# Expert pass loop: the token gather for each pass moved to the head of its own trip on the Tensor, Scalar and Vector engines

A Trainium2 kernel in raw Bass, reviewed for correctness before it was run.

## The reference

~~~python
import jax, jax.numpy as jnp
from jax import lax
import numpy as np
D_MODEL = 1024
BATCH = 1
SEQ = 256
DEPTH = 2
CHUNK = 64
N_META = 16
POOL_WINDOWS = (2, 4, 8, 16)
N_POOL_GROUPS = len(POOL_WINDOWS)
POOL_GROUP = D_MODEL // N_POOL_GROUPS
CONV_WIDTH = 3
D_FF = 7 * D_MODEL // 2
N_EXPERTS = 8
TOP_K = 2
EPS = 1e-6
N_POOL_LAYERS = (DEPTH + 1) // 2
N_CONV_LAYERS = DEPTH // 2
kernel_name = "hybrid_pool_shortconv_moe_encoder"
def rms_norm(x, g):
    xf = x.astype(jnp.float32)
    y = xf * lax.rsqrt(jnp.mean(xf * xf, axis=-1, keepdims=True) + EPS)
    return (y * g.astype(jnp.float32)).astype(x.dtype)
def pool_mixer(h, w_grp, scale):
    T = h.shape[1]
    hf = h.astype(jnp.float32)
    cs = jnp.cumsum(hf, axis=1)
    pos = jnp.arange(1, T + 1, dtype=jnp.float32)[:, None]
    outs = []
    for g, w in enumerate(POOL_WINDOWS):
        sl = slice(g * POOL_GROUP, (g + 1) * POOL_GROUP)
        c = cs[..., sl]
        lower = jnp.pad(c, ((0, 0), (w, 0), (0, 0)))[:, :T]
        mean = (c - lower) / jnp.minimum(pos, float(w))
        d = (mean - hf[..., sl]).astype(h.dtype)
        outs.append(jnp.einsum('btc,cd->btd', d, w_grp[g]))
    return jnp.concatenate(outs, axis=-1) * scale
def conv_mixer(h, w_in, conv_k, w_out):
    bcv = jnp.einsum('btd,de->bte', h, w_in)
    b, c, v = jnp.split(bcv, 3, axis=-1)
    u = c * v
    y = lax.conv_general_dilated(
        u, conv_k[:, None, :], window_strides=(1,), padding=[(CONV_WIDTH - 1, 0)],
        dimension_numbers=('NWC', 'WIO', 'NWC'), feature_group_count=u.shape[-1])
    return jnp.einsum('btd,de->bte', b * y, w_out)
def swiglu(h, w_gate, w_up, w_down):
    a = jnp.einsum('btd,df->btf', h, w_gate)
    u = jnp.einsum('btd,df->btf', h, w_up)
    return jnp.einsum('btf,fd->btd', jax.nn.silu(a) * u, w_down)
def moe_swiglu(h, router, w_gate, w_up, w_down):
    logits = jnp.einsum('btd,de->bte', h, router).astype(jnp.float32)
    top_v, top_i = lax.top_k(logits, TOP_K)
    top_w = jax.nn.softmax(top_v, axis=-1)
    gates = jnp.sum(jax.nn.one_hot(top_i, N_EXPERTS, dtype=jnp.float32) * top_w[..., None], axis=-2)
    gates = gates.astype(h.dtype)
    out = jnp.zeros_like(h)
    for e in range(N_EXPERTS):
        out = out + gates[..., e:e + 1] * swiglu(h, w_gate[e], w_up[e], w_down[e])
    return out
def setup_inputs(seed: int = 0) -> dict:
    key = jax.random.key(seed)
    ks = jax.random.split(key, 20)
    D, F, E, G, Dg = D_MODEL, D_FF, N_EXPERTS, N_POOL_GROUPS, POOL_GROUP
    Lp, Lc = N_POOL_LAYERS, N_CONV_LAYERS
    nrm = lambda k, s, sc: jax.random.normal(k, s, jnp.float32) * sc
    gain = lambda k, s: 1.0 + 0.05 * jax.random.normal(k, s, jnp.float32)
    return {
        "x": nrm(ks[0], (BATCH, SEQ, D), 1.0),
        "meta_tokens": nrm(ks[1], (N_META, D), 1.0),
        "pool_norm": gain(ks[2], (Lp, D)),
        "pool_w": nrm(ks[3], (Lp, G, Dg, Dg), Dg ** -0.5),
        "pool_scale": gain(ks[4], (Lp, D)),
        "dense_norm": gain(ks[5], (Lp, D)),
        "dense_w_gate": nrm(ks[6], (Lp, D, F), D ** -0.5),
        "dense_w_up": nrm(ks[7], (Lp, D, F), D ** -0.5),
        "dense_w_down": nrm(ks[8], (Lp, F, D), F ** -0.5),
        "conv_norm": gain(ks[9], (Lc, D)),
        "conv_w_in": nrm(ks[10], (Lc, D, 3 * D), D ** -0.5),
        "conv_kernel": nrm(ks[11], (Lc, CONV_WIDTH, D), CONV_WIDTH ** -0.5),
        "conv_w_out": nrm(ks[12], (Lc, D, D), D ** -0.5),
        "moe_norm": gain(ks[13], (Lc, D)),
        "moe_router": nrm(ks[14], (Lc, D, E), D ** -0.5),
        "moe_w_gate": nrm(ks[15], (Lc, E, D, F), D ** -0.5),
        "moe_w_up": nrm(ks[16], (Lc, E, D, F), D ** -0.5),
        "moe_w_down": nrm(ks[17], (Lc, E, F, D), F ** -0.5),
        "final_norm": gain(ks[18], (D,)),
    }
def reference(x, meta_tokens, pool_norm, pool_w, pool_scale, dense_norm, dense_w_gate, dense_w_up,
              dense_w_down, conv_norm, conv_w_in, conv_kernel, conv_w_out, moe_norm, moe_router,
              moe_w_gate, moe_w_up, moe_w_down, final_norm):
    B = x.shape[0]
    meta = jnp.broadcast_to(meta_tokens[None].astype(x.dtype), (B, N_META, x.shape[-1]))
    h = jnp.concatenate([meta, x], axis=1)
    for i in range(DEPTH):
        j = i // 2
        if i % 2 == 0:
            h = h + pool_mixer(rms_norm(h, pool_norm[j]), pool_w[j], pool_scale[j])
            h = h + swiglu(rms_norm(h, dense_norm[j]), dense_w_gate[j], dense_w_up[j], dense_w_down[j])
        else:
            h = h + conv_mixer(rms_norm(h, conv_norm[j]), conv_w_in[j], conv_kernel[j], conv_w_out[j])
            h = h + moe_swiglu(rms_norm(h, moe_norm[j]), moe_router[j], moe_w_gate[j], moe_w_up[j],
                               moe_w_down[j])
    out = rms_norm(h, final_norm)
    return out[:, N_META:]
_drawn_inputs = setup_inputs
def setup_inputs(seed=0):
    import zlib
    import numpy as np
    out = dict(_drawn_inputs(seed))
    spreads = {}
    factors = {}
    for name, (base, spread) in spreads.items():
        noise = np.random.default_rng([zlib.crc32(name.encode()), seed]).standard_normal(out[name].shape)
        drawn = base * np.exp(spread * noise) if base else spread * noise
        out[name] = __import__('jax').numpy.asarray(drawn.astype(out[name].dtype))
    for name, factor in factors.items():
        out[name] = (out[name] * factor).astype(out[name].dtype)
    return out
~~~

## The kernel before

This version passed the check below.

Parts that the change does not touch are left out, as marked.

~~~python
from contextlib import ExitStack
import concourse.bass as bass
from concourse import mybir
ACT = mybir.ActivationFunctionType
ALU = mybir.AluOpType
AX_X = mybir.AxisListType.X
F32 = mybir.dt.float32
F32R = mybir.dt.float32r
I32 = mybir.dt.int32
U32 = mybir.dt.uint32
P = 128
def build_encoder(nc, x, meta_tokens, pool_norm, pool_w, pool_scale, dense_norm, dense_w_gate,
                  dense_w_up, dense_w_down, conv_norm, conv_w_in, conv_kernel, conv_w_out,
                  moe_norm, moe_router, moe_w_gate, moe_w_up, moe_w_down, final_norm, out):
    SEQ, D = x.shape[1], x.shape[2]
    N_META = meta_tokens.shape[0]
    T = SEQ + N_META
    F = dense_w_gate.shape[2]
    E = moe_router.shape[2]
    TAPS = conv_kernel.shape[1]
    GROUPS, GW = pool_w.shape[1], pool_w.shape[2]
    WINDOWS = (2, 4, 8, 16)
    EPS = 1e-6
    KD = D // P
    KF = F // P
    NS = SEQ + TAPS - 1
    OLD = T - NS
    TT = SEQ // P
    STEPS = F // 512
    assert (KD, TT, GW, GROUPS, E, KF, STEPS, TAPS) == (8, 2, 256, 4, 8, 28, 7, 3)
    RING = 7
    GRAN, SUB = 2048, 1024
    G_GU = 1
    G_DN = G_GU + 2 * KF // 2
    G_CI = G_DN + KF // 2
    G_CO = G_CI + 3 * D // 256
    G_MOE = G_CO + D // 256
    PASS_G = 6 * STEPS
    PASS_S = 2 * PASS_G
    Q_MOE = 2 * G_MOE
    LEAD = 4
    M_LEAD = 6
    N_BANDS = 3 * len(WINDOWS) + 6
    BEHIND = 5
    assert PASS_S % RING == 0 and KF % RING == 0
    SPARE = 3
    ring_order = [(G_MOE + i) % RING for i in range(RING)]
# ... lines 48 to 51 left out
    def expert_granule(q):
        ahead, r = divmod(q - 2 * G_MOE, PASS_S)
        return r // 2, ahead
    with ExitStack() as ctx:
        def sem(name):
            return ctx.enter_context(nc.semaphore(name))
# ... lines 58 to 65 left out
        A_RAW, A_HI, A_LO = region(RING * GRAN * 4), region(RING * SUB * 4), region(RING * SUB * 4)
        A_AH, A_AL = region(KF * NS * 4), region(KF * NS * 4)
        A_NH, A_NL = region(KD * NS * 4), region(KD * NS * 4)
        A_XN, A_X = region(KD * T * 4), region(KD * T * 4)
# ... lines 70 to 74 left out
        X = place("X", A_X, [P, KD, T], F32)
# ... lines 76 to 84 left out
        band = place("band", A_AH, [P, len(WINDOWS) + 1, T], F32)
        hn_hi = place("hn_hi", A_AH, [P, TT, D], F32R)
        hn_lo = place("hn_lo", A_AL, [P, TT, D], F32R)
        xg_hi = place("xg_hi", A_AH + 8192, [P, KD, P], F32R)
        xg_lo = place("xg_lo", A_AL + 8192, [P, KD, P], F32R)
# ... lines 90 to 125 left out
        ps = ctx.enter_context(nc.psum_tensor("ps", [P, 8, 512], F32))
        TURNS = ((0, 0), (1, 0), (0, 1), (1, 1))
        RT_BANK, HT_BANK = (0, 1, 4, 5), (2, 3, 0, 1)
        PN, PS, DN, CN, MN, CK = 0, KD, 2 * KD, 3 * KD, 4 * KD, 5 * KD
# ... lines 130 to 145 left out
        arena_zero, rT_ready, racc_done, hnT_ready, hn_hi_done, hn_lo_done = (
            sem("arena_zero"), sem("rT_ready"), sem("racc_done"), sem("hnT_ready"), sem("hn_hi_done"), sem("hn_lo_done"))
        xg_done, lg_ready, mask_done, pos_ready, dlog, elog, route_done = (
            sem("xg_done"), sem("lg_ready"), sem("mask_done"), sem("pos_ready"), sem("dlog"),
            sem("elog"), sem("route_done"))
        t_ready, gath_ready, comb_ready, pt_ready = (
            sem("t_ready"), sem("gath_ready"),
            sem("comb_ready"), sem("pt_ready"))
        silu_done, mul_done, mTh_done, mTl_done, yh_done, yl_done = (
            sem("silu_done"), sem("mul_done"), sem("mTh_done"), sem("mTl_done"), sem("yh_done"), sem("yl_done"))
        xgh_done, xgl_done, pT_done, gs_done, pick_done, comb_added = (
            sem("xgh_done"), sem("xgl_done"), sem("pT_done"), sem("gs_done"), sem("pick_done"), sem("comb_added"))
        rn_done, gates_done, count_ready = sem("rn_done"), sem("gates_done"), sem("count_ready")
        ss_fin, rt_fin, o_done = sem("ss_fin"), sem("rt_fin"), sem("o_done")
# ... lines 160 to 174 left out
        def turn_after(s):
            return 12 * s + 11 if s < STEPS - 1 else PASS_S - 5
        block = ctx.enter_context(nc.Block())
        @block.sync
        def _(sp):
# ... lines 180 to 182 left out
            sp.dma_start(tok[0:T - 2 * P, 2, :], x[0, 2 * P - N_META:SEQ, :]).then_inc(tok_in[2], 16)
            def load(g, turns, src, dst_pat, **sizes):
                if g >= RING or not isinstance(turns, int):
                    sp.wait_ge(lo_done, 2 * (g - RING) + 2 + 2 * RING * turns)
                fill(g % RING, src, dst_pat, **sizes)
            def fill(slot, src, dst_pat, **sizes):
                sp.dma_start(raw[slot][:, :].rearrange(dst_pat, **sizes), src).then_inc(raw_full[slot], 16)
            def slot_free(j, t):
                slot = expert_slot[j]
                before_j = [i for i in range(j) if expert_slot[i] == slot]
                if before_j:
                    sp.wait_ge(lo_done, Q_MOE + 2 * before_j[-1] + 2 + PASS_S * t)
                elif not isinstance(t, int):
                    last = [i for i in range(PASS_G) if expert_slot[i] == slot][-1]
                    sp.wait_ge(lo_done, Q_MOE + 2 * last + 2 - PASS_S + PASS_S * t)
                elif slot < RING:
                    sp.wait_ge(lo_done, 2 * (G_MOE + j - RING) + 2)
# ... lines 200 to 253 left out
            expert(0)
            sp.wait_ge(route_done, 1)
            n_pass = sp.value_load(npass[0:1, 0:1], min_val=E, max_val=2 * E)
            with sp.Fori(1, n_pass) as t:
# ... lines 258 to 266 left out
        def _(pool):
# ... lines 268 to 285 left out
            for i, w in enumerate(windows):
                banded(pool.memset(band[:, i, :], 1.0 / w))
            assert WINDOWS[-1] == OLD + 2 and WINDOWS[-2] <= OLD
            pool.wait_ge(bands, made[0])
            banded(pool.memset(band[:, wide, OLD:OLD + 1], 1.0 / (OLD + 1)))
# ... lines 291 to 310 left out
        def _(act):
            act.sem_inc(silu_done, 1)
            act.sem_inc(pT_done, 1)
            prm_src = [(pool_norm, 1), (pool_scale, 1), (dense_norm, 1), (conv_norm, 1), (moe_norm, 1)]
            row = 0
            for src, _ in prm_src:
                act.dma_start(param_rows[row:row + KD, :], src[0].rearrange("(c p) -> c p", p=P)).then_inc(prm_in, 16)
                row += KD
            act.dma_start(param_rows[row:row + TAPS * KD, :],
# ... lines 320 to 399 left out
            while q < Q_MOE:
                hi(q)
                q += 1
            def residual_out(i):
                tt, h = TURNS[i]
                act.wait_ge(rT_ready, i + 1)
                nc.scalar.activation(racc[:, tt, 512 * h:512 * h + 512], ps[:, RT_BANK[i], :],
                                     ACT.Copy).then_inc(racc_done, 1)
            for i in range(KD // 2):
                for c in (2 * i, 2 * i + 1):
                    act.wait_ge(x_new, 2 * KD + c + 1)
                    nc.scalar.activation(xn_sq[:, c, :], X[:, c, N_META:T], ACT.Square).then_inc(sq_done, 1)
                if i < M_LEAD // 2:
                    hi(q)
                    hi(q + 1)
                    q += 2
            residual_out(0)
            residual_out(1)
            act.wait_ge(ss_ready, 3)
            nc.scalar.activation(rstd, ps[:, 7, 0:TT], ACT.Sqrt, bias=eps, scale=1.0 / D).then_inc(rt_done, 1)
            act.wait_ge(rn_done, 1)
            for i, (tt, h) in enumerate(TURNS):
                act.wait_ge(hnT_ready, i + 1)
                nc.scalar.activation(hn_hi[:, tt, 512 * h:512 * h + 512], ps[:, HT_BANK[i], :],
                                     ACT.Copy, scale=rstd[:, tt:tt + 1]).then_inc(hn_hi_done, 1)
            residual_out(2)
            residual_out(3)
            act.wait_ge(dlog, 1)
            nc.scalar.activation(gw[:, 1, :], gw[:, 0, :], ACT.Exp).then_inc(elog, 1)
            nc.scalar.activation(warm[:, 0:1], eps, ACT.Silu)
            act.wait_ge(hnT_ready, 2 * TT)
            act.dma_start(gfin[:, :], final_norm.rearrange("(a d) -> a d", a=1).to_broadcast([P, D])).then_inc(gfin_in, 16)
            def gathered(t):
                act.wait_ge(gath_ready, 3 * t + 1)
                nc.scalar.activation(xg_hi[:, :, :], ps[:, 6:8, :], ACT.Copy).then_inc(xgh_done, 1)
            def y_high(t):
                act.wait_ge(sub_done, Q_MOE + PASS_S * (t + 1))
                act.wait_ge(gs_done, 1 + t + 1)
                for h in range(2):
                    nc.scalar.activation(y_hi[:, 512 * h:512 * h + 512], ps[:, 4 + h, :], ACT.Copy,
                                         scale=slot_gate).then_inc(yh_done, 1)
            gathered(0)
            act.wait_ge(route_done, 1)
            n_pass = act.value_load(npass[0:1, 0:1], min_val=E, max_val=2 * E)
            with act.Fori(0, n_pass) as t:
                turns = t * (PASS_S // (2 * RING))
                for r in range(M_LEAD, PASS_S + M_LEAD):
                    for s in range(STEPS):
                        if r == up_step(s) + 4 + BEHIND:
                            act.wait_ge(sub_done, Q_MOE + PASS_S * t + up_step(s) + 4)
                            act.wait_ge(mul_done, 1 + STEPS * t + s)
                            nc.scalar.activation(silu_m[:, :], ps[:, 0, :], ACT.Silu).then_inc(silu_done, 1)
                        if r == turn_after(s) + 1 + (BEHIND if s < STEPS - 1 else 3):
                            act.wait_ge(t_ready, STEPS * t + s + 1)
                            nc.scalar.activation(mT_hi[:, :, :], ps[:, 2, :], ACT.Copy).then_inc(mTh_done, 1)
                    if r == up_end(2) + 1 + BEHIND:
                        act.wait_ge(pt_ready, t + 1)
                        nc.scalar.activation(pickT[:, :, :], ps[:, 3, 0:TT * P], ACT.Copy).then_inc(pT_done, 1)
                    if r == PASS_S + 3:
                        gathered(t + 1)
                    if r == PASS_S + 4:
                        y_high(t)
                    hi(Q_MOE + r, turns, t)
            nc.scalar.activation(warm[:, 1:2], eps, ACT.Sqrt)
            for tt in range(TT):
                act.wait_ge(comb_added, TT * n_pass + tt + 1)
                nc.scalar.activation(junk[:, :], racc[:, tt, :], ACT.Square, accum_out=ssum[:, tt:tt + 1]).then_inc(ss_fin, 1)
                act.wait_ge(ss_fin, tt + 1)
                nc.scalar.activation(rstd[:, tt:tt + 1], ssum[:, tt:tt + 1], ACT.Sqrt, bias=eps,
                                     scale=1.0 / D).then_inc(rt_fin, 1)
        @block.vector
        def _(dve):
            dve.sem_inc(dmul, 1)
            dve.sem_inc(dhid_lo, 1)
            dve.sem_inc(mul_done, 1)
            dve.sem_inc(gs_done, 1)
            dve.sem_inc(yl_done, 2)
            steps = [0]
            def link(ins):
                steps[0] += 1
                ins.then_inc(dve_step, 1)
                dve.wait_ge(dve_step, steps[0])
            def lo(q, turns=0):
                dve.wait_ge(hi_done, q + 1 + 2 * RING * turns)
                nc.vector.tensor_tensor(w_lo[:, q % RING, :],
                                        raw_sub(q),
                                        w_hi[:, q % RING, :].bitcast(F32), ALU.subtract).then_inc(lo_done, 1)
            def residual_lo(nn, c):
                gain = (DN, CN)[nn - 1]
                dve.wait_ge(nh_done, KD * nn + c + 1)
                nc.vector.scalar_tensor_tensor(out=n_lo[:, c, :], in0=X[:, c, OLD:T], scalar=prm[:, gain + c:gain + c + 1],
                                               in1=n_hi[:, c, :].bitcast(F32), op0=ALU.mult,
                                               op1=ALU.subtract).then_inc(nl_done, 1)
            def inverse(nn):
                dve.wait_ge(rt_done, nn)
                nc.vector.reciprocal(rs[:, :, :], rs[:, :, :]).then_inc(rs_done, 1)
                dve.wait_ge(rs_done, nn)
            dve.wait_ge(trt_done, 1)
            nc.vector.reciprocal(tss, tss).then_inc(trs_done, 1)
            dve.wait_ge(trs_done, 1)
            nc.vector.tensor_scalar(tok_n[:, 1, :], tok[:, 1, :], tss[:, 1:2], None, ALU.mult).then_inc(tn_dve, 1)
            R = T - 2 * P
# ... lines 502 to 611 left out
            for c in range(KD):
# ... lines 613 to 619 left out
                nc.vector.tensor_scalar(xg32[:, c, :], X[:, c, N_META:T], prm[:, MN + c:MN + c + 1], None,
                                        ALU.mult).then_inc(xg_done, 1)
                if c % 2 and c < M_LEAD:
                    lo(Q_MOE + c - 1)
                    lo(Q_MOE + c)
# ... lines 625 to 643 left out
            def normed_lo(i):
                tt, h = TURNS[i]
                at_ = slice(512 * h, 512 * h + 512)
                dve.wait_ge(hn_hi_done, i + 1)
                nc.vector.scalar_tensor_tensor(out=hn_lo[:, tt, at_], in0=ps[:, HT_BANK[i], :],
                                               scalar=rstd[:, tt:tt + 1], in1=hn_hi[:, tt, at_].bitcast(F32),
                                               op0=ALU.mult, op1=ALU.subtract).then_inc(hn_lo_done, 1)
            normed_lo(0)
# ... lines 652 to 654 left out
                                                scalar=1.0, in1=mask[:, :, :], op0=ALU.add, op1=ALU.mult))
            nc.vector.tensor_scalar(slot_of[:, :, E:2 * E], rank[:, :, :], -1.0 - P, None, ALU.add)
            link(nc.vector.tensor_scalar(slot_of[:, :, 0:E], rank[:, :, :], -1.0, None, ALU.add))
            def make_pick(t):
                for tt in range(TT):
                    ins = nc.vector.tensor_scalar(pick[:, tt, :], iota[:, :], slot_of[:, tt, bass.ds(t, 1)], None,
                                                  ALU.is_equal)
                ins.then_inc(pick_done, 1)
            make_pick(0)
            dve.wait_ge(count_ready, 1)
            link(nc.vector.tensor_reduce(cmax, ps[:, 7, 0:E], AX_X, ALU.max))
            link(nc.vector.tensor_scalar(cmax, cmax, float(P), float(E), ALU.is_gt, ALU.mult))
            nc.vector.tensor_scalar(npass[:, :], cmax, float(E), None, ALU.add).then_inc(route_done, 1)
            for i in range(1, 2 * TT):
                normed_lo(i)
            dve.wait_ge(elog, 1)
            link(nc.vector.tensor_scalar(gw[:, 2, :], gw[:, 1, :], 1.0, None, ALU.add))
            link(nc.vector.reciprocal(gw[:, 2, :], gw[:, 2, :]))
            link(nc.vector.tensor_tensor(gw[:, 3, :], gw[:, 1, :], gw[:, 2, :], ALU.mult))
            for tt in range(TT):
                link(nc.vector.tensor_scalar(gates[:, tt, :], oh1[:, tt, :], gw[:, 2, tt:tt + 1], None, ALU.mult))
                nc.vector.scalar_tensor_tensor(out=gates[:, tt, :], in0=oh2[:, tt, :], scalar=gw[:, 3, tt:tt + 1],
                                               in1=gates[:, tt, :], op0=ALU.mult, op1=ALU.add).then_inc(gates_done, 1)
            def gathered(t):
                for h, bank in enumerate((0, 3)):
                    dve.wait_ge(gath_ready, 3 * t + 2 + h)
                    nc.vector.tensor_copy(xg_lo[:, 4 * h:4 * h + 4, :],
                                          ps[:, bank, :].rearrange("p (k t) -> p k t", k=4)).then_inc(xgl_done, 1)
            def y_low(t):
                for h in range(2):
                    at_ = slice(512 * h, 512 * h + 512)
                    dve.wait_ge(yh_done, 2 * t + h + 1)
                    nc.vector.scalar_tensor_tensor(out=y_lo[:, at_], in0=ps[:, 4 + h, :], scalar=slot_gate,
                                                   in1=y_hi[:, at_].bitcast(F32), op0=ALU.mult,
                                                   op1=ALU.subtract).then_inc(yl_done, 1)
            def combined(t):
                for tt in range(TT):
                    b = (6, 2)[tt]
                    dve.wait_ge(comb_ready, TT * t + tt + 1)
                    nc.vector.tensor_tensor(racc[:, tt, :], ps[:, b:b + 2, :].rearrange("p a n -> p (a n)"),
                                            racc[:, tt, :], ALU.add).then_inc(comb_added, 1)
            gathered(0)
            dve.wait_ge(route_done, 1)
            n_pass = dve.value_load(npass[0:1, 0:1], min_val=E, max_val=2 * E)
            with dve.Fori(0, n_pass) as t:
                turns = t * (PASS_S // (2 * RING))
                for r in range(M_LEAD, PASS_S + M_LEAD):
                    if r == 11:
                        combined(t)
                    for s in range(STEPS):
                        if r == up_end(s) + BEHIND:
                            dve.wait_ge(silu_done, 1 + STEPS * t + s + 1)
                            dve.wait_ge(sub_done, Q_MOE + PASS_S * t + up_end(s) + 1)
                            nc.vector.tensor_tensor(hid_m[:, :], silu_m[:, :], ps[:, 1, :], ALU.mult).then_inc(mul_done, 1)
                        if r == turn_after(s) + (BEHIND if s < STEPS - 1 else 3):
                            dve.wait_ge(mTh_done, STEPS * t + s + 1)
                            nc.vector.tensor_tensor(mT_lo[:, :, :], ps[:, 2, :].rearrange("p (k t) -> p k t", k=4),
                                                    mT_hi[:, :, :].bitcast(F32), ALU.subtract).then_inc(mTl_done, 1)
                    if r == up_end(2) + BEHIND:
                        dve.wait_ge(pT_done, 1 + t + 1)
                        nc.vector.tensor_copy(slot_gate, ps[:, 3, TT * P:TT * P + 1]).then_inc(gs_done, 1)
                        make_pick(t + 1)
                    if r == PASS_S + 2:
                        gathered(t + 1)
                    if r == PASS_S + 4:
                        y_low(t)
                    lo(Q_MOE + r, turns)
            combined(n_pass)
            dve.wait_ge(gfin_in, 16)
            for tt in range(TT):
                dve.wait_ge(rt_fin, tt + 1)
                link(nc.vector.reciprocal(rstd[:, tt:tt + 1], rstd[:, tt:tt + 1]))
                nc.vector.scalar_tensor_tensor(out=racc[:, tt, :], in0=racc[:, tt, :], scalar=rstd[:, tt:tt + 1],
                                               in1=gfin[:, :], op0=ALU.mult, op1=ALU.mult).then_inc(o_done, 1)
        @block.tensor
        def _(pe):
            mm = nc.tensor.matmul
            def use(q, turns=0):
                pe.wait_ge(lo_done, q + 1 + 2 * RING * turns)
            def features(bank, n, sub_col, q, mov_hi, mov_lo, first, last):
                wh = w_hi[:, q % RING, sub_col:sub_col + P]
                wl = w_lo[:, q % RING, sub_col:sub_col + P]
                mm(ps[:, bank, 0:n], wh, mov_hi, start=first, stop=False)
                mm(ps[:, bank, 0:n], wh, mov_lo, start=False, stop=False)
                return mm(ps[:, bank, 0:n], wl, mov_hi, start=False, stop=last)
            def mean_square(nn, bank):
                for c in range(KD):
                    pe.wait_ge(sq_done, KD * (nn - 1) + c + 1)
                    last = mm(ps[:, bank, 0:NS], ones[:, :], xn[:, c * T:c * T + NS], start=(c == 0), stop=(c == KD - 1))
                last.then_inc(ss_ready, 1)
            pe.wait_ge(consts, 8)
            for a in range(2):
                pe.wait_ge(tok_in[a], 32 if a == 0 else 16)
                for h in range(2):
                    for k in range(4):
                        c = 4 * h + k
                        last = nc.tensor.transpose(ps[:, 2 * a + h, k * P:(k + 1) * P], tok[:, a, c * P:(c + 1) * P], ident[:, :])
                    last.then_inc(xT_ready, 1)
            R = T - 2 * P
            pe.wait_ge(tok_in[2], 16)
            for c in range(KD):
                last = nc.tensor.transpose(ps[:, 4, c * R:(c + 1) * R], tok[0:R, 2, c * P:(c + 1) * P], ident[0:R, 0:R])
            last.then_inc(xT_ready, 1)
            pe.wait_ge(prm_in, 16 * 6)
            nc.tensor.transpose(ps[:, 6, 0:64], param_rows[:, :], ident[0:64, 0:64]).then_inc(xT_ready, 1)
# ... lines 760 to 783 left out
            with pe.Fori(0, 2) as it:
                for n in range(STEPS):
# ... lines 786 to 790 left out
                    for part in range(2):
                        for s in range(2):
                            use(q, 2 * it)
                            for m in range(2):
                                for k in range(4):
                                    c = 4 * s + k
                                    if n == 0 and part == 0:
                                        pe.wait_ge(nl_done, KD + c + 1)
                                    last = features(b + 2 * part + m, NS, k * 256 + m * P, q, n_hi[:, c, :], n_lo[:, c, :],
# ... lines 800 to 803 left out
            for half in range(2):
                pe.wait_ge(dmul, 1 + 2 * STEPS - 1 + half)
                for i in range(2 * STEPS):
# ... lines 807 to 809 left out
                    for c in range(4):
                        for k in range(2):
                            f = 2 * i + k
                            last = features((4 * half + c + 4) % 8, NS, k * 512 + c * P, q, hid_hi[:, f, :], hid_lo[:, f, :],
                                            f == 0, f == KF - 1)
                        if i == 2 * STEPS - 1 and c < 3:
                            last.then_inc(dn_ready, 1)
                    last.then_inc(sub_done, 1)
# ... lines 818 to 820 left out
            for j in range(KD // 2):
                for part in range(3):
                    for s in range(2):
                        use(q)
                        if j and s == 0:
                            pe.wait_ge((c_taken, u_made, z_made)[part], j)
                        for m in range(2):
                            for k in range(4):
                                c = 4 * s + k
                                if j == 0 and part == 0 and m == 0:
                                    pe.wait_ge(nl_done, 2 * KD + c + 1)
                                last = features(2 * part + m, NS, k * 256 + m * P, q, n_hi[:, c, :], n_lo[:, c, :],
# ... lines 833 to 835 left out
            def statistics(pair):
                for c in (2 * pair, 2 * pair + 1):
                    pe.wait_ge(sq_done, 2 * KD + max(c, 1) + 1)
                    for tt in range(TT):
                        last = mm(ps[:, 7, tt:tt + 1], xn_sq[:, c, tt * P:(tt + 1) * P], ones[:, 0:1],
                                  start=(c == 0 and tt == 0), stop=(c == KD - 1), skip_group_check=True)
                if pair == KD // 2 - 1:
                    last.then_inc(ss_ready, 1)
                for c in (2 * pair, 2 * pair + 1):
                    pe.wait_ge(xg_done, c + 1)
                    for tt in range(TT):
                        last = mm(ps[:, 6, tt * E:(tt + 1) * E], xg32[:, c, tt * P:(tt + 1) * P], r32[:, c, :],
                                  start=(c == 0 and tt == 0), stop=(c == KD - 1), skip_group_check=True)
                if pair == KD // 2 - 1:
                    last.then_inc(lg_ready, 1)
            def turn(src, first, i, banks, ready):
                tt, h = TURNS[i]
                for k in range(4):
                    col = first + tt * P
                    last = nc.tensor.transpose(ps[:, banks[i], k * P:(k + 1) * P], src[:, 4 * h + k, col:col + P], ident[:, :])
                last.then_inc(ready, 1)
            for i in range(KD // 2):
                if i == 1:
                    pe.wait_ge(z_made, KD // 2)
                for s in range(2):
                    use(q)
                    for m in range(2):
                        for k in range(4):
                            c = 4 * s + k
                            if i == 0 and m == 0:
                                pe.wait_ge(z_lo_done, c // 2 + 1)
                            last = features((2 * i + m + 6) % 8, SEQ, k * 256 + m * P, q, hid_hi[:, c, 0:SEQ],
                                            hid_lo[:, c, 0:SEQ], c == 0, c == KD - 1)
                        if s == 1 and m == 0:
                            last.then_inc(co_ready, 1)
                    last.then_inc(sub_done, 1)
                    q += 1
                    if i and s == (i < 3):
                        if i == 1:
                            pe.wait_ge(rout_in, 16)
                        statistics(i - 1)
                        if i == 2:
                            turn(X, N_META, 0, RT_BANK, rT_ready)
                            turn(X, N_META, 1, RT_BANK, rT_ready)
            for i in range(2 * TT):
                if i == 2:
                    statistics(KD // 2 - 1)
                if i >= 2:
                    pe.wait_ge(racc_done, i - 1)
                turn(xg32, 0, i, HT_BANK, hnT_ready)
            turn(X, N_META, 2, RT_BANK, rT_ready)
            turn(X, N_META, 3, RT_BANK, rT_ready)
            pe.wait_ge(mask_done, 1)
            for tt in range(TT):
                o = ps[:, 6, 32 + tt * E:32 + (tt + 1) * E]
                for s in range(tt):
                    mm(o, ones[:, :], mask[:, s, :], start=(s == 0), stop=False)
                last = mm(o, before[:, :], mask[:, tt, :], start=(tt == 0), stop=True)
            last.then_inc(pos_ready, 1)
            for tt in range(TT):
                last = mm(ps[:, 7, 0:E], ones[:, :], mask[:, tt, :], start=(tt == 0), stop=(tt == TT - 1))
            last.then_inc(count_ready, 1)
            def gather(t):
                for src, banks in ((hn_hi, (6, 7)), (hn_lo, (0, 3))):
                    if src is hn_lo and isinstance(t, int):
                        pe.wait_ge(hn_lo_done, 2 * TT)
                    for c in range(KD):
                        if src is hn_hi and c == KD // 2 and isinstance(t, int):
                            pe.wait_ge(route_done, 1)
                        for tt in range(TT):
                            last = mm(ps[:, banks[c // 4], (c % 4) * P:(c % 4 + 1) * P], src[:, tt, c * P:(c + 1) * P],
                                      pick[:, tt, :], start=(tt == 0), stop=(tt == TT - 1))
                        if c == KD - 1 or (src is hn_lo and c == KD // 2 - 1):
                            last.then_inc(gath_ready, 1)
            def combine(t):
                pe.wait_ge(pT_done, 1 + t)
                for h in range(2):
                    pe.wait_ge(yl_done, 2 * t + h + 1)
                    for tt in range(TT):
                        o = ps[:, (6, 2)[tt] + h, :]
                        mm(o, pickT[:, tt, :], y_hi[:, 512 * h:512 * h + 512], start=True, stop=False)
                        last = mm(o, pickT[:, tt, :], y_lo[:, 512 * h:512 * h + 512], start=False, stop=True)
                        if h == 1:
                            last.then_inc(comb_ready, 1)
            def stream(bank, q, turns, piece, k, tok_hi, tok_lo, first, last_one):
                o = ps[:, bank, :]
                wh = w_hi[:, q % RING, piece * 512:piece * 512 + 512]
                wl = w_lo[:, q % RING, piece * 512:piece * 512 + 512]
                mm(o, tok_hi, wh, start=first, stop=False)
                mm(o, tok_hi, wl, start=False, stop=False)
                return mm(o, tok_lo, wh, start=False, stop=last_one)
            pe.wait_ge(pick_done, 1)
            pe.wait_ge(hn_hi_done, 2 * TT)
            gather(0)
            pe.wait_ge(arena_zero, 3)
            pe.wait_ge(racc_done, 4)
            n_pass = pe.value_load(npass[0:1, 0:1], min_val=E, max_val=2 * E)
            with pe.Fori(0, n_pass) as t:
                turns = t * (PASS_S // (2 * RING))
                r = 0
                def up_like(bank):
                    nonlocal r
                    for i in range(4):
                        q = Q_MOE + r
                        use(q, turns)
                        if r == 2:
                            pe.wait_ge(xgl_done, 2 * t + 2)
                        for k in range(2):
                            c = 2 * i + k
                            last = stream(bank, q, turns, k, k, xg_hi[:, c, :], xg_lo[:, c, :], c == 0, c == KD - 1)
                        last.then_inc(sub_done, 1)
                        r += 1
                def turn_hidden(s):
                    pe.wait_ge(mul_done, 1 + STEPS * t + s + 1)
                    if s == 0:
                        pe.wait_ge(comb_added, TT * t + TT)
                    for k in range(4):
                        last = nc.tensor.transpose(ps[:, 2, k * P:(k + 1) * P], hid_m[:, k * P:(k + 1) * P], ident[:, :])
                    last.then_inc(t_ready, 1)
                def down(s):
                    nonlocal r
                    pe.wait_ge(mTl_done, STEPS * t + s + 1)
                    for k in range(4):
                        q = Q_MOE + r
                        use(q, turns)
                        for h in range(2):
                            last = stream(4 + h, q, turns, h, k, mT_hi[:, k, :], mT_lo[:, k, :], s == 0 and k == 0,
                                          s == STEPS - 1 and k == 3)
                        last.then_inc(sub_done, 1)
                        r += 1
                for s in range(STEPS):
                    if s == 0:
                        pe.wait_ge(xgh_done, t + 1)
                        pe.wait_ge(xgl_done, 2 * t + 1)
                    pe.wait_ge(silu_done, 1 + STEPS * t + s)
                    up_like(0)
                    if s >= 1:
                        turn_hidden(s - 1)
                    pe.wait_ge(mul_done, 1 + STEPS * t + s)
                    up_like(1)
                    if s == 0:
                        combine(t)
                    if s == 2:
                        pe.wait_ge(comb_added, TT * t + TT)
                        pe.wait_ge(gates_done, TT)
                        for tt in range(TT):
                            nc.tensor.transpose(ps[:, 3, tt * P:(tt + 1) * P], pick[:, tt, :].bitcast(F32), ident[:, :])
                        for tt in range(TT):
                            last = mm(ps[:, 3, TT * P:TT * P + 1], pick[:, tt, :].bitcast(F32),
                                      gates[:, tt, bass.ds(t % E, 1)], start=(tt == 0), stop=(tt == TT - 1))
                        last.then_inc(pt_ready, 1)
                    if s >= 1:
                        down(s - 1)
                pe.wait_ge(pick_done, t + 2)
                pe.wait_ge(pT_done, 1 + t + 1)
                pe.wait_ge(gs_done, 1 + t + 1)
                pe.wait_ge(silu_done, 1 + STEPS * t + STEPS)
                turn_hidden(STEPS - 1)
                gather(t + 1)
                down(STEPS - 1)
            combine(n_pass)
_INS = ["x", "meta_tokens", "pool_norm", "pool_w", "pool_scale", "dense_norm", "dense_w_gate", "dense_w_up",
        "dense_w_down", "conv_norm", "conv_w_in", "conv_kernel", "conv_w_out", "moe_norm", "moe_router",
        "moe_w_gate", "moe_w_up", "moe_w_down", "final_norm"]
def kernel(**inputs):
    import numpy as np
    import concourse.bacc as bacc
    from concourse import mybir as mb
    from concourse.bass_utils import run_bass_kernel_spmd
    nc = bacc.Bacc("TRN2", target_bir_lowering=False, num_devices=1)
    arrays, args = {}, []
    for name in _INS:
        a = np.ascontiguousarray(inputs[name])
        arrays[name] = a
        args.append(nc.dram_tensor(name, a.shape, mb.dt.from_np(a.dtype), kind="ExternalInput").ap())
    o = nc.dram_tensor("out", arrays["x"].shape, mb.dt.from_np(arrays["x"].dtype), kind="ExternalOutput").ap()
    build_encoder(nc, *args, o)
    r = run_bass_kernel_spmd(nc, [arrays], core_ids=[0])
    return r.results[0]["out"]
~~~

## The change

Each trip of the expert loop should gather its own tokens. The old form gathered pass 0 before the loop and pass t+1 near the end of trip t. `gather(t)` and the two `gathered(t)` evacuations now open the trip, with the PSUM guard waits restated for that position. This removes the special case for an integer t and the unused gather after the last pass.

~~~diff
--- before.py
+++ after.py
@@ -437,13 +437,13 @@
                 act.wait_ge(gs_done, 1 + t + 1)
                 for h in range(2):
                     nc.scalar.activation(y_hi[:, 512 * h:512 * h + 512], ps[:, 4 + h, :], ACT.Copy,
                                          scale=slot_gate).then_inc(yh_done, 1)
-            gathered(0)
             act.wait_ge(route_done, 1)
             n_pass = act.value_load(npass[0:1, 0:1], min_val=E, max_val=2 * E)
             with act.Fori(0, n_pass) as t:
                 turns = t * (PASS_S // (2 * RING))
+                gathered(t)
                 for r in range(M_LEAD, PASS_S + M_LEAD):
                     for s in range(STEPS):
                         if r == up_step(s) + 4 + BEHIND:
                             act.wait_ge(sub_done, Q_MOE + PASS_S * t + up_step(s) + 4)
@@ -454,10 +454,8 @@
                             nc.scalar.activation(mT_hi[:, :, :], ps[:, 2, :], ACT.Copy).then_inc(mTh_done, 1)
                     if r == up_end(2) + 1 + BEHIND:
                         act.wait_ge(pt_ready, t + 1)
                         nc.scalar.activation(pickT[:, :, :], ps[:, 3, 0:TT * P], ACT.Copy).then_inc(pT_done, 1)
-                    if r == PASS_S + 3:
-                        gathered(t + 1)
                     if r == PASS_S + 4:
                         y_high(t)
                     hi(Q_MOE + r, turns, t)
             nc.scalar.activation(warm[:, 1:2], eps, ACT.Sqrt)
@@ -692,13 +690,13 @@
                     b = (6, 2)[tt]
                     dve.wait_ge(comb_ready, TT * t + tt + 1)
                     nc.vector.tensor_tensor(racc[:, tt, :], ps[:, b:b + 2, :].rearrange("p a n -> p (a n)"),
                                             racc[:, tt, :], ALU.add).then_inc(comb_added, 1)
-            gathered(0)
             dve.wait_ge(route_done, 1)
             n_pass = dve.value_load(npass[0:1, 0:1], min_val=E, max_val=2 * E)
             with dve.Fori(0, n_pass) as t:
                 turns = t * (PASS_S // (2 * RING))
+                gathered(t)
                 for r in range(M_LEAD, PASS_S + M_LEAD):
                     if r == 11:
                         combined(t)
                     for s in range(STEPS):
@@ -713,10 +711,8 @@
                     if r == up_end(2) + BEHIND:
                         dve.wait_ge(pT_done, 1 + t + 1)
                         nc.vector.tensor_copy(slot_gate, ps[:, 3, TT * P:TT * P + 1]).then_inc(gs_done, 1)
                         make_pick(t + 1)
-                    if r == PASS_S + 2:
-                        gathered(t + 1)
                     if r == PASS_S + 4:
                         y_low(t)
                     lo(Q_MOE + r, turns)
             combined(n_pass)
@@ -896,13 +892,11 @@
                 last = mm(ps[:, 7, 0:E], ones[:, :], mask[:, tt, :], start=(tt == 0), stop=(tt == TT - 1))
             last.then_inc(count_ready, 1)
             def gather(t):
                 for src, banks in ((hn_hi, (6, 7)), (hn_lo, (0, 3))):
-                    if src is hn_lo and isinstance(t, int):
+                    if src is hn_lo:
                         pe.wait_ge(hn_lo_done, 2 * TT)
                     for c in range(KD):
-                        if src is hn_hi and c == KD // 2 and isinstance(t, int):
-                            pe.wait_ge(route_done, 1)
                         for tt in range(TT):
                             last = mm(ps[:, banks[c // 4], (c % 4) * P:(c % 4 + 1) * P], src[:, tt, c * P:(c + 1) * P],
                                       pick[:, tt, :], start=(tt == 0), stop=(tt == TT - 1))
                         if c == KD - 1 or (src is hn_lo and c == KD // 2 - 1):
@@ -923,17 +917,21 @@
                 wl = w_lo[:, q % RING, piece * 512:piece * 512 + 512]
                 mm(o, tok_hi, wh, start=first, stop=False)
                 mm(o, tok_hi, wl, start=False, stop=False)
                 return mm(o, tok_lo, wh, start=False, stop=last_one)
-            pe.wait_ge(pick_done, 1)
             pe.wait_ge(hn_hi_done, 2 * TT)
-            gather(0)
             pe.wait_ge(arena_zero, 3)
             pe.wait_ge(racc_done, 4)
+            pe.wait_ge(route_done, 1)
             n_pass = pe.value_load(npass[0:1, 0:1], min_val=E, max_val=2 * E)
             with pe.Fori(0, n_pass) as t:
                 turns = t * (PASS_S // (2 * RING))
                 r = 0
+                pe.wait_ge(pick_done, t + 1)
+                pe.wait_ge(pT_done, 1 + t)
+                pe.wait_ge(gs_done, 1 + t)
+                pe.wait_ge(silu_done, 1 + STEPS * t)
+                gather(t)
                 def up_like(bank):
                     nonlocal r
                     for i in range(4):
                         q = Q_MOE + r
@@ -985,14 +983,9 @@
                                       gates[:, tt, bass.ds(t % E, 1)], start=(tt == 0), stop=(tt == TT - 1))
                         last.then_inc(pt_ready, 1)
                     if s >= 1:
                         down(s - 1)
-                pe.wait_ge(pick_done, t + 2)
-                pe.wait_ge(pT_done, 1 + t + 1)
-                pe.wait_ge(gs_done, 1 + t + 1)
-                pe.wait_ge(silu_done, 1 + STEPS * t + STEPS)
                 turn_hidden(STEPS - 1)
-                gather(t + 1)
                 down(STEPS - 1)
             combine(n_pass)
 _INS = ["x", "meta_tokens", "pool_norm", "pool_w", "pool_scale", "dense_norm", "dense_w_gate", "dense_w_up",
         "dense_w_down", "conv_norm", "conv_w_in", "conv_kernel", "conv_w_out", "moe_norm", "moe_router",
~~~

## The check

The check is the build for the chip, then a run in the instruction-level simulator with its race detector on. The run must end, and the outputs must be finite and agree with the reference within bounds. The ways it can end:

A. it passes
B. a data race: two accesses to the same memory (SBUF, PSUM or DRAM) that nothing orders, a PSUM bank conflict among them
C. a semaphore race: a wait that different increments can meet, or an increment or clear that is not ordered with a wait and can change what the wait sees
D. deadlock or hang: instructions wait on each other for ever, whether the build finds the cycle, the simulator stops, or the run times out
E. NaN or inf turns up in an output or on the way
F. wrong values: finite, but they differ from the reference by more than the check allows
G. a read of memory that was never written or still holds another tile's data, or an access out of bounds
H. the build refuses the kernel: no space, an operand or instruction that the hardware rules do not allow, or a check of the builder such as low-precision accumulation
I. the chip stops the program with an error

## The review, before the run

**Counts**
- `gather` increments `gath_ready` three times per trip. ACT waits for `3*t+1`; DVE waits for `3*t+2` and `3*t+3`. These match from t=0.
- `xgh_done` rises by 1 and `xgl_done` by 2 per trip. PE waits for `t+1`, `2*t+1` and, at r==2, `2*t+2`. No wait expects the dropped gather of pass n_pass.
- The new guards are `pick_done >= t+1`, `pT_done >= 1+t`, `gs_done >= 1+t` and `silu_done >= 1+STEPS*t`. They are the old trip-end guards with t+1 replaced by t. The initial increments of 1 and `make_pick(0)` satisfy them at t=0.

**PSUM banks written by `gather(t)`**
- Banks 6 and 7, t>0: the last reader is `combined(t-1)`. PE waited for its `comb_added` in `turn_hidden(0)` of trip t-1.
- Banks 6 and 7, t=0: the rank read from bank 6 precedes `pick_done`. The count read from bank 7 precedes `route_done`, and PE now waits for that before `value_load`, which replaces the deleted wait inside `gather`. The `rstd` read of bank 7 precedes `hn_hi_done`.
- Bank 0: the `silu_done` guard covers the last SiLU read. At t=0, `hn_lo_done >= 4` covers `normed_lo`, and `hn_hi_done` covers ACT.
- Bank 3: `pT_done` and `gs_done` cover the pick evacuations. `comb_added` covers the previous combine.
- Next writers: `up_like(0)` reuses bank 0 after `xgl_done >= 2*t+1`. `combine(t)` reuses banks 6, 7 and 3 after `xgh_done` and `xgl_done >= 2*t+2`.
- Final `combine(n_pass)`: the direct trip-end `gs_done` wait is gone. The order on bank 3 survives through `gs_done`, ACT `y_high`, `yh_done`, DVE `y_low`, `yl_done`, PE. `pT_done` is waited for inside `combine`.

**SBUF reuse**
- `xg_hi` and `xg_lo` are overwritten only after `gath_ready` of trip t. That increment sits on a matmul issued after every `up_like` of trip t-1. The Trainium skill's TensorE page says matmuls complete in program order, so the old reads are finished.
- `pick` is rewritten by `make_pick(t+1)` only after `pT_done >= t+2`. That follows the trip's gather, transposes and gate matmul.
- `hid_m`, `mT_hi`, `mT_lo` and banks 4 and 5 keep their old waits.

**Deadlock**
- Trip end: PE turns the last hidden step after sub 79. ACT copies `mT_hi` at r=83 and DVE forms `mT_lo` at r=82, before `lo(82)`. PE then needs subs 80 to 83. None of this needs the next gather.
- `y_high` at r=88 waits for all 84 subs, which `down(6)` now reaches without a gather in between.
- Trip boundary: ACT and DVE finish r=89, then wait on `gath_ready`. PE's gather needs only counts from the finished trip. Subs 0 to 5 are already prepared when PE resumes, and later ones follow `gathered`.
- DVE `combined(t)` at r=11 needs PE through sub 7. `lo(6)` and `lo(7)` come earlier.
- Entry: PE now waits for `arena_zero`, `racc_done` and `route_done` before the first gather. ACT issues all four residual copies before its loop. DVE sends `route_done` and all `normed_lo` before its loop.

**Numerics and build**
- Operands, start/stop flags, layouts and accumulation order are unchanged. The loop expressions are forms already used.

**Least trusted place**
`pe.wait_ge(arena_zero, 3)` now precedes `gather(0)`. Its producer is in omitted lines. If that producer waited on the first gather, entry would deadlock. The gather's sources must stay live through every pass, so clearing scratch has no reason to depend on it.

Chances: A 91%, B 3%, C 1%, D 3%, E 0.3%, F 0.7%, G 0.5%, H 0.4%, I 0.1%.

Forecast: A

## The result

The version passed the check.

## An earlier try

An earlier version of this change read memory that it had not written, or went out of bounds:

~~~text
RuntimeError: Attempt to read data for sbuf tensor npass_108 (id: 65) accessed memory that's uninitialized
~~~

From that version to this one:

~~~diff
--- before.py
+++ after.py
@@ -915,18 +915,19 @@
                 o = ps[:, bank, :]
                 wh = w_hi[:, q % RING, piece * 512:piece * 512 + 512]
                 wl = w_lo[:, q % RING, piece * 512:piece * 512 + 512]
                 mm(o, tok_hi, wh, start=first, stop=False)
                 mm(o, tok_hi, wl, start=False, stop=False)
                 return mm(o, tok_lo, wh, start=False, stop=last_one)
             pe.wait_ge(hn_hi_done, 2 * TT)
             pe.wait_ge(arena_zero, 3)
             pe.wait_ge(racc_done, 4)
+            pe.wait_ge(route_done, 1)
             n_pass = pe.value_load(npass[0:1, 0:1], min_val=E, max_val=2 * E)
             with pe.Fori(0, n_pass) as t:
                 turns = t * (PASS_S // (2 * RING))
                 r = 0
                 pe.wait_ge(pick_done, t + 1)
                 pe.wait_ge(pT_done, 1 + t)
                 pe.wait_ge(gs_done, 1 + t)
                 pe.wait_ge(silu_done, 1 + STEPS * t)
                 gather(t)
~~~

## Which parts matter

Each of these was run through the same check:

- the change without its part at lines 441 to 441 (from `gathered(0)`) of the kernel before: failed with a data race ("RaceCondition: Single-core race (core 0) / WRITE(xg_hi_74) without proper synchronization with prior op WRITE(xg_hi_74) which is Activation instruction #234, but this WRITE is only synchronized with Activation instructions through #230. / Prior Instruction I-1241 : ACT Activation wait:S[gath_ready]>=1 out=[dt.float32r@xg_hi_74_set:[[1024, 128], [1, 1024]]] in=[dt.float32@ps_set+3072:[[4096, 128], [1, 1024]], 0, 1, 0] func=ActivationFunctionType.Copy  update:S[xgh_done]++1")
- the change without its part at lines 900 to 932 (from `if src is hn_lo and isinstance(t, int):`) of the kernel before: failed with a data race ("PsumBankConflict: PSUM bank conflict (core 0): PE WRITE(ps) and the earlier Activation READ(ps) both use PSUM bank 6, partitions 0-31, and nothing orders them: the earlier instruction is Activation instruction #234 and engine PE is only synchronized with Activation instructions through #230. Two engines may not access one 2048-byte PSUM bank within the same 32-partition quadrant at the same time, reads included and whether or not their bytes overlap (here partitions 0-127 on Activation and 0-127 on PE): the bank is one single-ported RAM per partition and")
- the change without its part at lines 936 to 994 (from `def up_like(bank):`) of the kernel before: deadlocked ("DeadlockException: Deadlock detected! / simulate(): machine quiescent with 7 timeline(s) still parked — deadlock: /   core 0 I-1260: parked on SemWait { wait: SyncWait { sync_type: semaphore, id: 166, ant_name: Some("gath_ready"), wait_mode: sem_ge_reg, wait_value: None, wait_reg: Some("Activation_tmp_1257") }, receive_overhead_ns: 8 }")

## Why

**The load of `npass`.** DVE writes `npass` and then increments `route_done`. In the old kernel PE's only wait for it sat inside `gather(0)`, under `c == KD // 2 and isinstance(t, int)`, ahead of `pe.value_load(npass[0:1, 0:1], ...)`. Moving the gather into the loop puts the load first. The earlier try had `hn_hi_done`, `arena_zero` and `racc_done` before the load. None of them follows the write of `npass`, and the run stopped with "Attempt to read data for sbuf tensor npass_108". The passing version differs only by `pe.wait_ge(route_done, 1)`, so that line decides between the two.

The same wait guards PSUM bank 7. `make_pick(0)` comes before DVE's `tensor_reduce` of `ps[:, 7, 0:E]`, so `pick_done >= 1` does not cover that read, while `gather(0)` writes bank 7 from c = 4. No run isolates this second duty.

**One gather, one evacuation.** PE's `gather(t)` adds three to `gath_ready`. ACT waits for `3 * t + 1` and DVE for `3 * t + 2` and `3 * t + 3`. At t = 0 that is 1, 2 and 3.

- With ACT's pre-loop `gathered(0)` kept, both it and the first trip's copy wait for a count of 1, so one gather satisfies both. They write `xg_hi` one after the other, and the `route_done` wait between them does not order the two writes. The detector reported WRITE against WRITE. The prior instruction carries the immediate wait `S[gath_ready]>=1`, the pre-loop form.
- With the part at lines 900 to 932 left out, PE runs `gather(0)` and then `gather(t)` at t = 0. No loop-head guard waits for `xgh_done`, so the second gather may write bank 6 while ACT still reads it. The run stopped with a bank 6 conflict between PE and ACT.

So the loop-head guards are sufficient only when each pass is gathered once.

**The position of the gather.** With the part from line 936 left out, PE has no gather before its trip. In PE's code the first block holds `pe.wait_ge(xgh_done, t + 1)`, and `gather(t + 1)` stands at the trip's end. On ACT, `gathered(t)` opens the trip with the `gath_ready` wait and then increments `xgh_done`. PE therefore waits for ACT's copy, and ACT waits for a gather that lies behind PE's wait. The run deadlocked with a register-valued wait on `gath_ready` parked.

**Guard values.** `pick_done >= t + 1`, `pT_done >= 1 + t`, `gs_done >= 1 + t` and `silu_done >= 1 + STEPS * t` are the old trip-end values with t + 1 replaced by t. At t = 0 each is 1, met by `make_pick(0)` or by an initial `sem_inc`. Keeping `pick_done, t + 2` would hang: `make_pick(t + 1)` comes after `gathered(t)` on DVE, which needs this gather (not run).

**Trip boundary.** ACT and DVE prepare r = 84 to 89, the next trip's first six subs, before parking on the gather. `down(STEPS - 1)` needs subs r = 80 to 83 and the trip's last `mT_lo`, and `y_high` needs the 84 subs it completes. Neither needs the next gather.

**Reuse of `xg_hi` and `xg_lo`.** They are overwritten after a `gath_ready` increment on a matmul issued after the previous trip's `up_like` reads. The Trainium skill's TensorE page says matmuls complete in program order.

**Not settled.** None of the four loop-head guards was removed singly, and some look implied: `silu_done` by the `mul_done` wait in `turn_hidden(STEPS - 1)`, for instance (not run). `n_pass` is 8 or 16 depending on the data, and the value that ran is not shown. The producer of `arena_zero` is in omitted lines. No timing is shown.

## On a chip

The order across engines rests on explicit semaphores in the code, and the race detector accepted it; no run on a chip is shown. The Trainium skill's PSUM page says a bank collision on hardware ends in an error status with wrong data, so routing data that takes the other trip count would still need a run. Speed is also open: the gather no longer sits ahead of the last `down`, and nothing shown times it.

## The review in hindsight

The forecast was right. The deciding step was: "PE now waits for that before `value_load`, which replaces the deleted wait inside `gather`." It saw that a wait had been deleted from the moved helper, and that the added line restores it. The earlier try shows that this line separates a pass from a failure.

The review filed that step under bank 7 only. It did not say that `npass` itself would be read before it was written, which is how the try without the line failed first.

Its least trusted place was `pe.wait_ge(arena_zero, 3)`, whose producer is left out above. Suspicion there was reasonable, but the visible risk was the neighbouring `route_done` wait.

The count check of `gath_ready` against both `gathered` functions was sound. It could have added that no loop-head guard waits for `xgh_done`, so a leftover pre-loop gather would not be kept apart from the first trip's, as the bank 6 run showed.

## What to carry to other kernels

When a helper moves into or out of a loop, list every wait inside it and find which later lines outside it also relied on those waits. Here a register load of the trip count relied on a wait inside the first gather.
When a prologue call becomes a per-trip call, change the producer and all its consumers together: a leftover consumer raced, a leftover producer collided in PSUM, and a producer left only at the trip's end deadlocked.
Restate each guard for the new position and check its value at trip 0.
